# Encoder layer with attention, recurrence, memory and product-key experts

A Trainium2 kernel in Tile, and a series of changes to it. Each change is traced through the code, then its result is given.

The kernel computes one encoder layer over 1024 tokens of width 1024. `normed` and `transposed` scale the rows and lay them out as a high F32R part plus a remainder, `mm3` multiplies such pairs with three matmuls into PSUM, and the LRU, window-attention and memory-attention branches put their results in `br_d`. `merge_group` then takes the row tiles in groups of 3, 2 and 3, gates and merges the branches, and picks expert keys in `routing`. The five "d" tiles go through all experts in `dense_experts`, while `Gathers` fetches single expert rows for the three "g" tiles, issuing up to `UB` gathers ahead of the arithmetic. Tile inserts the semaphores and hands out the slots of each tag; the body of `dense_experts` stands under `tc.manual_schedule()`, where the order of the code is kept.

## The inputs

The reference program's inputs, by name, type and shape:

~~~text
x: float32 [1, 1024, 1024]
mem: float32 [1, 256, 1024]
positions: int32 [1, 1024]
g_mix: float32 [1, 1024]
g_mem: float32 [1, 1024]
w_in: float32 [1, 1024, 6400]
gate_b: float32 [1, 3072]
attn_sink: float32 [1, 6]
conv_w: float32 [1, 4, 768]
conv_b: float32 [1, 768]
lru_wr: float32 [1, 2, 6, 128, 128]
lru_br: float32 [1, 2, 768]
lru_wi: float32 [1, 2, 6, 128, 128]
lru_bi: float32 [1, 2, 768]
lru_lambda: float32 [1, 2, 768]
w_mem_kv: float32 [1, 1024, 1024]
p_attn: float32 [1, 768, 1024]
p_lru: float32 [1, 768, 1024]
p_mem: float32 [1, 512, 1024]
w_out: float32 [1, 1024, 1024]
g_ffn: float32 [1, 1024]
w_peer_q: float32 [1, 1024, 2048]
peer_sub_keys: float32 [1, 8, 2, 128, 128]
peer_u: float32 [1, 16384, 1024]
peer_v: float32 [1, 16384, 1024]
g_final: float32 [1024]
~~~

## The kernel

This version passes the check below. Parts that the changes do not touch are left out, as marked.

~~~python
from contextlib import ExitStack
import numpy as np
import concourse.bass as bass
import concourse.tile as tile
from concourse import mybir
from concourse._compat import with_exitstack
F32 = mybir.dt.float32
F32R = mybir.dt.float32r
BF = mybir.dt.bfloat16
I32 = mybir.dt.int32
U32 = mybir.dt.uint32
AF = mybir.ActivationFunctionType
OP = mybir.AluOpType
AX = mybir.AxisListType
PSUM = bass.MemoryType.PSUM
DRAM = bass.MemoryType.DRAM
T = 1024
D = 1024
DC = D // 128
NT = T // 128
M = 256
HD = 128
SCALE = HD ** -0.5
NEG = -1e30
EPS = 1e-6
NE = 16384
GROUPS = [("d", 3), ("d", 2), ("g", 3)]
HP = 3000
WB = {0: (4, 3), 1: (4, 3), 2: (4, 2)}
NHELD = 4
LO_A, LO_B, LO_U, LO_V = "PV", "P", "P", "P"
UB = 5
RB = 2
SB = 2
GQ = 4
TG = 32
CQ, CK, CV, CX, CL, CM, CG = 0, 6, 8, 10, 16, 22, 26
BOUND = []
LENS = []
# ... lines 40 to 45 left out
NCAND = _p
@with_exitstack
def encoder_layer(ctx, tc, x, mem, pos, g_mix, g_mem, w_in, gate_b, sink, conv_w, conv_b, lru_wr, lru_br,
# ... lines 49 to 55 left out
    ND = tiles.count("d")
    consts = ctx.enter_context(tc.tile_pool(name="consts", bufs=1, side="right"))
    small = ctx.enter_context(tc.tile_pool(name="small", bufs=4, side="right"))
    pes = ExitStack()
    pmm = pes.enter_context(tc.tile_pool(name="pmm", bufs=4, space=PSUM))
    ptr = pes.enter_context(tc.tile_pool(name="ptr", bufs=2, space=PSUM))
    pss = pes.enter_context(tc.tile_pool(name="pss", bufs=2, space=PSUM))
    dram = ctx.enter_context(tc.tile_pool(name="dram", bufs=1, space=DRAM))
    br_d = dram.tile([16, 128, T], F32, name="br_d")
    xn_d = dram.tile([NT, 128, D], F32, name="xn_d")
    h2_d = dram.tile([NT, 128, D], F32, name="h2_d")
    ht_d = dram.tile([2, 128, DC, T], F32, name="ht_d")
    NTG = ND * 128 // TG
    if ND:
        g_d = dram.tile([NTG, 128, 128, TG], F32, name="g_d")
    def const(name, shape, src, dt=F32, eng=None):
        t = consts.tile(shape, dt, name=name)
        (eng or nc.sync).dma_start(t, src)
        return t
    jp = consts.tile([128, 128], I32, name="jp")
    nc.gpsimd.iota(jp, pattern=[[1, 128]], base=0, channel_multiplier=-1)
    ident = consts.tile([128, 128], F32, name="ident")
    nc.vector.tensor_scalar(ident, jp, 0.0, None, op0=OP.is_equal)
    iota_f = consts.tile([128, 128], F32, name="iota_f")
    nc.gpsimd.iota(iota_f, pattern=[[1, 128]], base=0, channel_multiplier=0, allow_small_or_imprecise_dtypes=True)
    gmix = const("gmix", [128, DC], g_mix)
    gmem = const("gmem", [128, DC], g_mem)
    gffn = const("gffn", [128, DC], g_ffn_c)
    rx = consts.tile([128, NT], F32, name="rx")
    def rsqrt(v, n, pool, y=None):
        if y is None:
            y = pool.tile([128, n], F32, name="rs_y")
        t = pool.tile([128, n], F32, name="rs_t")
        nc.vector.tensor_scalar(y.bitcast(I32), v.bitcast(I32), -0.5, 1597463007.0, op0=OP.mult, op1=OP.add)
        for _ in range(3):
            nc.vector.tensor_mul(t, y, y)
            nc.vector.scalar_tensor_tensor(t, t, -0.5, v, op0=OP.mult, op1=OP.mult)
            nc.vector.scalar_tensor_tensor(y, t, 1.5, y, op0=OP.add, op1=OP.mult)
        return y
    def rms(xts, junks, pool=None, to=None):
        pool = pool or small
        n = len(xts)
        v = pool.tile([128, n], F32, name="vv")
        for k in range(n):
            nc.scalar.activation(junks[k], xts[k], AF.Square, accum_out=v[:, k:k + 1])
        nc.vector.tensor_scalar(v, v, 1.0 / D, EPS, op0=OP.mult, op1=OP.add)
        return rsqrt(v, n, pool, to)
    def mm3(ps, terms, first=True, last=True):
        n = len(terms)
        for k, (lh, ll, rh, rl) in enumerate(terms):
            s = first and k == 0
            e = last and k == n - 1
            nc.tensor.matmul(ps, lh, rh, start=s, stop=False)
            nc.tensor.matmul(ps, lh, rl, start=False, stop=False)
            nc.tensor.matmul(ps, ll, rh, start=False, stop=e)
    turn = {}
    wbufs = [2, 2]
    def split(hi, lo, raw, engines):
        nc.scalar.activation(hi, raw, AF.Copy)
        k = turn[engines] = turn.get(engines, -1) + 1
        eng = nc.gpsimd if engines[k % len(engines)] == "P" else nc.vector
        eng.tensor_sub(lo, raw, hi)
    def load_w(pool, src, engines, nc_=DC):
        raw = pool.tile([128, DC, 128], F32, name="w_raw", bufs=wbufs[0])
        nc.sync.dma_start(raw[:, :nc_], src)
        hi = pool.tile([128, DC, 128], F32R, name="w_hi", bufs=wbufs[1])
        lo = pool.tile([128, DC, 128], F32R, name="w_lo", bufs=wbufs[1])
        split(hi[:, :nc_], lo[:, :nc_], raw[:, :nc_], engines)
        return hi, lo
    def load_w256(pool, wide, src0, src1, engines):
        hi = wide.tile([128, DC, 256], F32R, name="wv_hi", bufs=1)
        lo = wide.tile([128, DC, 256], F32R, name="wv_lo", bufs=1)
        for k, src in enumerate((src0, src1)):
            raw = pool.tile([128, DC, 128], F32, name="w_raw", bufs=wbufs[0])
            nc.sync.dma_start(raw, src)
            split(hi[:, :, k * 128:(k + 1) * 128], lo[:, :, k * 128:(k + 1) * 128], raw, engines)
        return hi, lo
    def transposed(xs, gcol, hi, lo):
        n = len(xs)
        for dc in range(DC):
            p = ptr.tile([128, n, 128], F32, name="tr")
            for k in range(n):
                nc.tensor.transpose(p[:, k], xs[k][:, dc * 128:(dc + 1) * 128], ident)
            pv = p.rearrange("p a b -> p (a b)")
            nc.scalar.activation(hi[:, dc], pv, AF.Copy, scale=gcol[:, dc:dc + 1])
            nc.vector.scalar_tensor_tensor(lo[:, dc], pv, gcol[:, dc:dc + 1], hi[:, dc], op0=OP.mult,
                                           op1=OP.subtract)
    def normed(pool, srcs, to=None, have=None):
        n = len(srcs)
        xt = [pool.tile([128, D], F32, name="xin", bufs=n) for _ in srcs]
        xs = [pool.tile([128, D], F32, name="xs", bufs=n) for _ in srcs]
        for k in range(n):
            nc.sync.dma_start(xt[k], srcs[k])
        r = have if have is not None else rms(xt, xs, to=to)
        for k in range(n):
            nc.vector.tensor_scalar(xs[k], xt[k], r[:, k:k + 1], None, op0=OP.mult)
        return xs
    with ExitStack() as pa:
        ah = pa.enter_context(tc.tile_pool(name="ah", bufs=1, side="left"))
        wp = pa.enter_context(tc.tile_pool(name="wpa", bufs=2, side="left"))
        h_hi = ah.tile([128, DC, T], F32R, name="h_hi")
        h_lo = ah.tile([128, DC, T], F32R, name="h_lo")
        with tc.tile_pool(name="xa", bufs=2, side="left", reuse_waits="tile") as xa:
            for half in range(2):
                xs = normed(xa, [x[(half * 4 + k) * 128:(half * 4 + k + 1) * 128] for k in range(4)],
                            to=rx[:, half * 4:half * 4 + 4])
                hs_ = slice(half * 512, (half + 1) * 512)
                transposed(xs, gmix, h_hi[:, :, hs_], h_lo[:, :, hs_])
                nc.sync.dma_start(ht_d[0, :, :, hs_], h_hi[:, :, hs_].bitcast(F32))
                nc.sync.dma_start(ht_d[1, :, :, hs_], h_lo[:, :, hs_].bitcast(F32))
        def proj(src, evac, wide=2):
            hi, lo = load_w(wp, src, LO_A)
            for nh in range(2):
                ps = pmm.tile([128, 512], F32, name="mm")
                sl = slice(nh * 512, (nh + 1) * 512)
                mm3(ps, [(hi[:, dc], lo[:, dc], h_hi[:, dc, sl], h_lo[:, dc, sl]) for dc in range(DC)])
                evac(ps, sl)
        mk = pa.enter_context(tc.tile_pool(name="memkv", bufs=1, side="left", reuse_waits="tile"))
        km = mk.tile([128, 4, M], F32, name="km")
        vm = mk.tile([128, 2, 512], F32, name="vm")
        with tc.tile_pool(name="memx", bufs=1, side="left", reuse_waits="tile") as mp:
            m_hi = mp.tile([128, DC, M], F32R, name="m_hi")
            m_lo = mp.tile([128, DC, M], F32R, name="m_lo")
            xs = normed(mp, [mem[k * 128:(k + 1) * 128] for k in range(2)])
            transposed(xs, gmem, m_hi, m_lo)
            for h in range(4):
                hi, lo = load_w(wp, w_mem[h], LO_A)
                ps = pmm.tile([128, M], F32, name="mm")
                mm3(ps, [(hi[:, dc], lo[:, dc], m_hi[:, dc], m_lo[:, dc]) for dc in range(DC)])
                nc.scalar.activation(km[:, h], ps, AF.Copy)
            for q in range(2):
                hi, lo = load_w256(wp, mp, w_mem[4 + 2 * q], w_mem[5 + 2 * q], LO_A)
                for mb in range(2):
                    ps = pmm.tile([128, 256], F32, name="mm")
                    sl = slice(mb * 128, (mb + 1) * 128)
                    mm3(ps, [(m_hi[:, dc, sl], m_lo[:, dc, sl], hi[:, dc], lo[:, dc]) for dc in range(DC)])
                    nc.scalar.activation(vm[:, mb, q * 256:(q + 1) * 256], ps, AF.Copy)
        with tc.tile_pool(name="lru", bufs=1, side="left", reuse_waits="tile") as lp, \
                tc.tile_pool(name="lruc", bufs=1, side="left", reuse_waits="tile") as lc:
            wr = lc.tile([128, 2, 6, 128], F32, name="wr")
            nc.sync.dma_start(wr, lru_wr)
            wi = lc.tile([128, 2, 6, 128], F32, name="wi")
            nc.sync.dma_start(wi, lru_wi)
            cw = lc.tile([128, 6, 4], F32, name="cw")
            nc.sync.dma_start(cw, conv_w)
            cb = lc.tile([128, 6], F32, name="cb")
            nc.sync.dma_start(cb, conv_b)
            rb = lc.tile([128, 3, 12], F32, name="rb")
# ... lines 204 to 206 left out
            hb = lc.tile([128, 2, 12], F32, name="hb")
            nc.vector.tensor_scalar(hb, rb[:, 0:2], 0.5, None, op0=OP.mult)
            sp = lc.tile([128, 6, 12], F32, name="sp")
            nc.vector.tensor_scalar(sp[:, 0], rb[:, 2], -1.0, 0.0, op0=OP.mult, op1=OP.max)
            nc.scalar.activation(sp[:, 1], rb[:, 2], AF.Abs)
            nc.scalar.activation(sp[:, 1], sp[:, 1], AF.Exp, scale=-1.0)
            nc.vector.tensor_scalar(sp[:, 2], sp[:, 1], 2.0, None, op0=OP.add)
            nc.vector.reciprocal(sp[:, 2], sp[:, 2])
# ... lines 215 to 225 left out
            for b in range(6):
                xp = lp.tile([128, T + 3], F32, name="xp")
# ... lines 228 to 230 left out
                xc = lp.tile([128, T], F32, name="xc", bufs=2)
                nc.scalar.activation(xc, xp[:, 0:T], AF.Identity, scale=cw[:, b, 0:1], bias=cb[:, b:b + 1])
                for j in range(1, 4):
                    nc.vector.scalar_tensor_tensor(xc, xp[:, j:j + T], cw[:, b, j:j + 1], xc, op0=OP.mult, op1=OP.add)
                gl = lp.tile([128, T], F32, name="gl", bufs=2)
                proj(w_in[CL + b], lambda ps, sl: nc.scalar.activation(gl[:, sl], ps, AF.Gelu_apprx_tanh))
                hs = []
                for d in range(2):
                    c = d * 6 + b
                    tr = lp.tile([128, T], F32, name="l_r", bufs=2)
                    ti = lp.tile([128, T], F32, name="l_i", bufs=2)
                    for wt, dst, k in ((wr, tr, 0), (wi, ti, 1)):
                        for nh in range(2):
                            ps = pss.tile([128, 512], F32, name="ss")
                            sl = slice(nh * 512, (nh + 1) * 512)
                            nc.tensor.matmul(ps, wt[:, d, b], xc[:, sl], start=True, stop=True)
                            nc.scalar.activation(dst[:, sl], ps, AF.Tanh, scale=0.5, bias=hb[:, k, c:c + 1])
                    th = lp.tile([128, T], F32, name="l_t", bufs=2)
                    nc.scalar.activation(th, tr, AF.Tanh, scale=sp2[:, c:c + 1], bias=sp2[:, c:c + 1])
                    nc.scalar.activation(tr, tr, AF.Exp, scale=sp4n[:, c:c + 1], bias=sp4n[:, c:c + 1])
                    aa = lp.tile([128, T], F32, name="l_a", bufs=2)
                    nc.vector.tensor_scalar(tr, tr, 0.5, 0.5, op0=OP.mult, op1=OP.add)
# ... lines 253 to 267 left out
        aq = pa.enter_context(tc.tile_pool(name="aq", bufs=1, side="left", reuse_waits="tile"))
        qT = aq.tile([128, 8, T], F32, name="qT")
        vt = aq.tile([128, NT, 256], F32, name="vt")
        with tc.tile_pool(name="rope", bufs=1, side="left", reuse_waits="tile") as rp:
            pi = rp.tile([32, T], I32, name="pi")
            nc.sync.dma_start(pi, pos.to_broadcast([32, T]))
            cosT = rp.tile([32, T], F32, name="cosT")
            sinT = rp.tile([32, T], F32, name="sinT")
            ang = rp.tile([32, T], F32, name="ang")
            fr = rp.tile([32, 2], F32, name="fr")
# ... lines 278 to 281 left out
            n1 = rp.tile([32, T], F32, name="n1")
            n2 = rp.tile([32, T], F32, name="n2")
# ... lines 284 to 307 left out
            for h in (6, 7, 0, 1, 2, 3, 4, 5):
                def ev(ps, sl, h=h):
                    nc.scalar.activation(qT[:, h, sl], ps, AF.Copy)
                proj(w_in[CQ + h], ev)
                rot = rp.tile([32, T], F32, name="rot", bufs=2)
# ... lines 313 to 318 left out
            for t in range(NT):
                ps = pmm.tile([128, 256], F32, name="mm")
                sl = slice(t * 128, (t + 1) * 128)
                mm3(ps, [(h_hi[:, dc, sl], h_lo[:, dc, sl], hi[:, dc], lo[:, dc]) for dc in range(DC)])
                nc.scalar.activation(vt[:, t], ps, AF.Copy)
        mp = pa.enter_context(tc.tile_pool(name="mema", bufs=1, side="left", reuse_waits="tile"))
        qm = mp.tile([128, 4, T], F32, name="qm")
        for h in range(4):
            proj(w_in[CM + h], lambda ps, sl, h=h: nc.scalar.activation(qm[:, h, sl], ps, AF.Copy))
        with tc.tile_pool(name="att", bufs=2, side="left", reuse_waits="tile") as ap:
            maskb = ap.tile([128, 384], F32, name="maskb", bufs=1)
# ... lines 330 to 332 left out
            snk = ap.tile([128, 6], F32, name="snk", bufs=1)
            nc.sync.dma_start(snk, sink.to_broadcast([128, 6]))
            for n in range(NT):
                b0, b1 = max(0, n - 1), min(NT, n + 2)
                W = (b1 - b0) * 128
                off = (b0 - (n - 1)) * 128
                qs = slice(n * 128, (n + 1) * 128)
                for kv in range(2):
                    sp_ = ap.tile([128, 3, 384], F32, name="sp_")
                    for g in range(3):
                        ps = pss.tile([128, 384], F32, name="ss")
                        nc.tensor.matmul(ps[:, :W], qT[:, kv * 3 + g, qs], qT[:, 6 + kv, b0 * 128:b1 * 128],
                                         start=True, stop=True)
                        nc.vector.tensor_add(sp_[:, g, :W], ps[:, :W], maskb[:, off:off + W])
                    st = small.tile([128, 5, 3], F32, name="st")
# ... lines 348 to 353 left out
                    for g in range(3):
                        nc.scalar.activation(sp_[:, g, :W], sp_[:, g, :W], AF.Exp, scale=SCALE, bias=st[:, 1, g:g + 1],
                                             accum_out=st[:, 3, g:g + 1])
                    nc.vector.tensor_add(st[:, 3], st[:, 3], st[:, 2])
# ... lines 358 to 360 left out
                    po = pmm.tile([128, 384], F32, name="mm")
                    for s in range(b1 - b0):
                        p = ptr.tile([128, 3, 128], F32, name="tr")
                        for g in range(3):
                            nc.tensor.transpose(p[:, g], sp_[:, g, s * 128:(s + 1) * 128], ident)
                        pt = ap.tile([128, 384], F32, name="pt", bufs=3)
# ... lines 367 to 369 left out
                    ob = ap.tile([128, 3, 128], F32, name="ob")
                    nc.vector.tensor_copy(ob.rearrange("p a b -> p (a b)"), po)
                    nc.sync.dma_start(br_d[kv * 3:kv * 3 + 3, :, qs].rearrange("c p t -> p c t"), ob)
        for n in range(NT):
            qs = slice(n * 128, (n + 1) * 128)
            sm = mp.tile([128, 4, M], F32, name="sm", bufs=2)
            st = small.tile([128, 3, 4], F32, name="stm")
            for hh in range(2):
                ps = pss.tile([128, 2, M], F32, name="ss")
                for k in range(2):
                    nc.tensor.matmul(ps[:, k], qm[:, 2 * hh + k, qs], km[:, 2 * hh + k], start=True, stop=True)
                nc.vector.tensor_reduce(out=st[:, 0, 2 * hh:2 * hh + 2], in_=ps, axis=AX.X, op=OP.max)
                nc.vector.tensor_scalar(st[:, 0, 2 * hh:2 * hh + 2], st[:, 0, 2 * hh:2 * hh + 2], -SCALE, None, op0=OP.mult)
                for k in range(2):
                    h = 2 * hh + k
                    nc.scalar.activation(sm[:, h], ps[:, k], AF.Exp, scale=SCALE, bias=st[:, 0, h:h + 1],
                                         accum_out=st[:, 1, h:h + 1])
            nc.vector.reciprocal(st[:, 2], st[:, 1])
            for h in range(4):
                nc.vector.tensor_scalar(sm[:, h], sm[:, h], st[:, 2, h:h + 1], None, op0=OP.mult)
            po = pmm.tile([128, 4, 128], F32, name="mm")
            pts = []
            for mb in range(2):
                p = ptr.tile([128, 4, 128], F32, name="tr")
                for h in range(4):
                    nc.tensor.transpose(p[:, h], sm[:, h, mb * 128:(mb + 1) * 128], ident)
                pt = mp.tile([128, 4, 128], F32, name="ptm", bufs=4)
# ... lines 397 to 402 left out
            ob = mp.tile([128, 4, 128], F32, name="obm", bufs=2)
            nc.vector.tensor_copy(ob, po)
            nc.sync.dma_start(br_d[12:16, :, qs].rearrange("c p t -> p c t"), ob)
    keep = ctx.enter_context(tc.tile_pool(name="keep", bufs=1, side="right", reuse_waits="tile"))
    mkes = ExitStack()
    mk = mkes.enter_context(tc.tile_pool(name="mk", bufs=1, side="left", reuse_waits="tile"))
    grb = mk.tile([128, D], F32, name="grb")
    nc.sync.dma_start(grb, g_ffn_r.to_broadcast([128, D]))
    gbv = mk.tile([128, 24], F32, name="gbv")
    nc.sync.dma_start(gbv, gate_b)
    nc.vector.tensor_scalar(gbv, gbv, 0.5, None, op0=OP.mult)
    skt = mk.tile([128, 16, 128], F32, name="skt")
    nc.sync.dma_start(skt, subk)
    bndf = mk.tile([128, 48], F32, name="bndf")
    nc.sync.dma_start(bndf, bounds.to_broadcast([128, 48]))
    bnd = mk.tile([128, 3, 16], BF, name="bnd")
    nc.vector.tensor_copy(bnd.rearrange("p a b -> p (a b)"), bndf)
    NR = ND * 128
    h2_hi = keep.tile([128, DC, NR], F32R, name="h2_hi")
    h2_lo = keep.tile([128, DC, NR], F32R, name="h2_lo")
    route = {}
    def top_keys(rt, v1, ix, sc):
        s2 = rt.tile([128, 128], F32, name="s2", bufs=2)
        nc.vector.max(out=v1[:, 0:8], in_=sc)
        nc.vector.max_index(ix[:, 0:8], v1[:, 0:8], sc)
        nc.vector.match_replace(out=s2, in_to_replace=v1[:, 0:8], in_values=sc, imm_value=-3e38)
        nc.vector.max(out=v1[:, 8:16], in_=s2)
        nc.vector.max_index(ix[:, 8:16], v1[:, 8:16], s2)
    def routing(rt, t, v1, ix):
        ixf = rt.tile([128, 8, 2, 16], BF, name="ixf")
        nc.vector.tensor_copy(ixf.rearrange("p a b c -> p (a b) c"), ix)
        vv = v1.rearrange("p (a b) c -> p a b c", b=2)
        cand = rt.tile([128, 8, NCAND], F32, name="cand")
# ... lines 436 to 441 left out
        bv = rt.tile([128, 8, 16], F32, name="bv")
        bp = rt.tile([128, 8, 16], U32, name="bp")
        for h in range(8):
            c2 = rt.tile([128, NCAND], F32, name="c2", bufs=2)
# ... lines 446 to 450 left out
        bpf = rt.tile([128, 8, 16], BF, name="bpf")
        nc.vector.tensor_copy(bpf, bp)
        ge = rt.tile([128, 8, 16, 15], BF, name="ge")
        nc.vector.tensor_tensor(ge, bpf[:, :, :, None].to_broadcast([128, 8, 16, 15]),
                                bnd[:, 0, 0:15][:, None, None, :].to_broadcast([128, 8, 16, 15]), op=OP.is_ge)
        gx = rt.tile([128, 8, 16, 16], BF, name="gx")
        dif = rt.tile([128, 8, 15], BF, name="dif")
        nc.vector.tensor_sub(dif, ixf[:, :, 0, 1:16], ixf[:, :, 0, 0:15])
        sel = (keep if tiles[t] == "g" else mk).tile([128, 3, 128], F32, name=f"sel{t}")
# ... lines 460 to 465 left out
        nc.vector.tensor_add(fi, fi, ixf[:, :, 0, 0:1].to_broadcast([128, 8, 16]))
        nc.vector.tensor_mul(gxv, ge, bnd[:, 1, 0:15][:, None, None, :].to_broadcast([128, 8, 16, 15]))
        st = rt.tile([128, 8, 16], F32, name="stt")
        stb = rt.tile([128, 8, 16], BF, name="stb")
        nc.vector.tensor_reduce(out=st, in_=gxv, axis=AX.X, op=OP.add)
        nc.vector.tensor_sub(stb, bpf, st)
        nc.vector.tensor_tensor(gx, stb[:, :, :, None].to_broadcast([128, 8, 16, 16]),
                                bnd[:, 2][:, None, None, :].to_broadcast([128, 8, 16, 16]), op=OP.is_equal)
        nc.vector.tensor_mul(gx, gx, ixf[:, :, 1, :][:, :, None, :].to_broadcast([128, 8, 16, 16]))
        nc.vector.tensor_reduce(out=fj, in_=gx, axis=AX.X, op=OP.add)
        nc.vector.tensor_sub(gt, bv, bv[:, :, 0:1].to_broadcast([128, 8, 16]))
        nc.scalar.activation(sel[:, 2], sel[:, 2], AF.Exp)
        sm = rt.tile([128, 2, 8], F32, name="gsm")
# ... lines 479 to 482 left out
    def merge_group(gi, t0, n, kind, r0):
        N = n * 128
        reg = slice(r0 * 128, r0 * 128 + N)
        tok = slice(t0 * 128, t0 * 128 + N)
        wbufs[:] = WB[gi]
        def pool(name, bufs=1):
            return tc.tile_pool(name=name, bufs=bufs, side="left", reuse_waits="tile")
        with pool("wpb", 2) as wq, pool("mgm") as mm_:
            mg = mm_.tile([128, DC, N], F32, name="mg")
            if kind == "d":
                hh, hl = h2_hi[:, :, reg], h2_lo[:, :, reg]
            else:
                hh = mm_.tile([128, DC, N], F32R, name="hh")
                hl = mm_.tile([128, DC, N], F32R, name="hl")
            with tc.high_priority(offset=HP):
                nc.sync.dma_start(hh.bitcast(F32), ht_d[0, :, :, tok])
                nc.sync.dma_start(hl.bitcast(F32), ht_d[1, :, :, tok])
            with pool("mg1") as s1:
                for br, c0, ncx in ((1, 6, 6), (0, 0, 6), (2, 12, 4)):
                    bts = []
                    for c in range(ncx):
                        raw = s1.tile([128, N], F32, name="b_raw", bufs=2)
                        nc.sync.dma_start(raw, br_d[c0 + c, :, tok])
                        bt = s1.tile([128, 2, N], F32R, name="b_hl", bufs=7)
                        split(bt[:, 0], bt[:, 1], raw, "V")
                        bts.append(bt)
                    for f in range(DC):
                        hi, lo = load_w(wq, w_in[CG + br * 8 + f], LO_B)
                        pg = pmm.tile([128, N], F32, name="mm")
                        mm3(pg, [(hi[:, dc], lo[:, dc], hh[:, dc], hl[:, dc]) for dc in range(DC)])
                        sg = s1.tile([128, N], F32, name="sg", bufs=2)
                        nc.scalar.activation(sg, pg, AF.Tanh, scale=0.5, bias=gbv[:, br * 8 + f:br * 8 + f + 1])
                        hi, lo = load_w(wq, p_all[f, :, c0:c0 + ncx], LO_B, ncx)
                        pp = pmm.tile([128, N], F32, name="mm")
# ... lines 517 to 522 left out
            with pool("mg2") as s2:
                xn = s2.tile([128, n, D], F32, name="xn")
                for k in range(n):
                    nc.sync.dma_start(xn[:, k], x[(t0 + k) * 128:(t0 + k + 1) * 128])
                with pool("mgh") as sh:
                    mh = sh.tile([128, DC, N], F32R, name="mh")
                    ml = sh.tile([128, DC, N], F32R, name="ml")
                    for f in range(DC):
                        nc.scalar.activation(mh[:, f], mg[:, f], AF.Copy, scale=0.5)
                        nc.vector.scalar_tensor_tensor(ml[:, f], mg[:, f], 0.5, mh[:, f], op0=OP.mult, op1=OP.subtract)
                    for f in range(DC):
                        hi, lo = load_w(wq, w_out[f], LO_B)
                        ps = pmm.tile([128, N], F32, name="mm")
                        mm3(ps, [(hi[:, dc], lo[:, dc], mh[:, dc], ml[:, dc]) for dc in range(DC)])
                        ev = sh.tile([128, N], F32, name="ev", bufs=2)
                        nc.scalar.activation(ev, ps, AF.Copy)
                        p = ptr.tile([128, n, 128], F32, name="tr")
# ... lines 540 to 543 left out
                with pool("mgx") as sx:
                    xss = [sx.tile([128, D], F32, name="xs", bufs=n) for k in range(n)]
                    r = rms([xn[:, k] for k in range(n)], xss)
                    for k in range(n):
                        xs = xss[k]
                        nc.vector.tensor_scalar(xs, xn[:, k], r[:, k:k + 1], None, op0=OP.mult)
                        nc.sync.dma_start(xn_d[t0 + k], xn[:, k])
                        if kind == "g":
                            h2 = sx.tile([128, D], F32, name="h2")
                            nc.vector.tensor_mul(h2, xs, grb)
                            nc.sync.dma_start(h2_d[t0 + k], h2)
                    transposed(xss, gffn, hh, hl)
            with tc.tile_pool(name="mg3", bufs=1, side="right", reuse_waits="tile") as s3:
                v1 = [s3.tile([128, 16, 16], F32, name="v1", bufs=n) for k in range(n)]
                ix = [s3.tile([128, 16, 16], U32, name="ix", bufs=n) for k in range(n)]
                for f in range(16):
                    hi, lo = load_w(wq, w_pq[f], LO_B)
                    ps = pmm.tile([128, N], F32, name="mm")
                    mm3(ps, [(hi[:, dc], lo[:, dc], hh[:, dc], hl[:, dc]) for dc in range(DC)])
                    qp = s3.tile([128, N], F32, name="qp", bufs=2)
                    nc.scalar.activation(qp, ps, AF.Copy)
                    p = pss.tile([128, n, 128], F32, name="ss")
                    for k in range(n):
                        nc.tensor.matmul(p[:, k], qp[:, k * 128:(k + 1) * 128], skt[:, f], start=True, stop=True)
                    sc = s3.tile([128, n, 128], F32, name="sc", bufs=3)
                    nc.scalar.activation(sc, p, AF.Copy)
                    for k in range(n):
                        top_keys(s3, v1[k][:, f], ix[k][:, f], sc[:, k])
                for k in range(n):
                    routing(s3, t0 + k, v1[k], ix[k])
    gfr = keep.tile([128, D], F32, name="gfr")
    nc.sync.dma_start(gfr, g_final.to_broadcast([128, D]))
    def finish(pool, t, acc, o):
        r = rms([acc], [o], pool)
        nc.vector.scalar_tensor_tensor(o, acc, r, gfr, op0=OP.mult, op1=OP.mult)
        nc.sync.dma_start(out[t * 128:(t + 1) * 128], o)
    class Gathers:
        def __init__(self, ts):
            self.steps = [(t, ph, q) for t in ts for ph in range(2) for q in range(128)]
            self.issued = self.done = 0
            self.u, self.st = {}, {}
        def issue(self):
# ... lines 586 to 588 left out
            if t not in self.st:
                sel = route[t]
                idf = gath.tile([128, 128], F32, name="idf", bufs=1)
                nc.vector.scalar_tensor_tensor(idf, sel[:, 0], 128.0, sel[:, 1], op0=OP.mult, op1=OP.add)
                idx = gath.tile([128, 128], I32, name="idx")
                nc.vector.tensor_copy(idx, idf)
                h2 = gath.tile([128, D], F32, name="h2g", bufs=1)
                nc.sync.dma_start(h2, h2_d[t])
                ac = gath.tile([128, 128], F32, name="ac")
                self.st[t] = [idx, h2, ac, None]
            u = gath.tile([128, D], F32, name="u", bufs=UB)
            nc.gpsimd.indirect_dma_start(out=u, out_offset=None, in_=v_tab if ph else u_tab,
# ... lines 601 to 603 left out
        def op(self):
# ... lines 605 to 607 left out
            u = self.u.pop(self.done)
            idx, h2, ac, acc = self.st[t]
            if ph == 0:
                junk = gath.tile([128, D], F32, name="junk", bufs=1)
                nc.vector.tensor_tensor_reduce(out=junk, in0=u, in1=h2, scale=1.0, scalar=0.0, op0=OP.mult,
                                               op1=OP.add, accum_out=ac[:, q:q + 1])
                if q == 0:
                    acc = self.st[t][3] = gath.tile([128, D], F32, name="accg", bufs=1)
                    nc.sync.dma_start(acc, xn_d[t])
                if q == 127:
                    nc.scalar.activation(ac, ac, AF.Gelu_apprx_tanh)
            else:
                if q == 0:
                    nc.vector.tensor_mul(ac, ac, route[t][:, 2])
                nc.vector.scalar_tensor_tensor(acc, u, ac[:, q:q + 1], acc, op0=OP.mult, op1=OP.add)
                if q == 127:
                    finish(gath, t, acc, gath.tile([128, D], F32, name="junk", bufs=1))
            self.done += 1
        def run(self, n):
            for _ in range(n):
                while self.issued < min(len(self.steps), self.done + UB):
                    self.issue()
                self.op()
    def dense_gates(dp, t, d):
        sel = route[t]
        if True:
            selT = dp.tile([128, 3, 128], F32, name="selT")
            p = ptr.tile([128, 3, 128], F32, name="tr")
# ... lines 636 to 638 left out
            for g in range(128 // TG):
                gs = dp.tile([128, 128, TG], F32, name="gs", bufs=1)
                for q in range(TG // 4):
                    p = pss.tile([128, 4, 128], F32, name="ss")
                    tt = g * TG + q * 4
                    oj = dp.tile([128, 4, 128], F32, name="oj")
# ... lines 645 to 647 left out
                    for r in range(4):
                        oi = dp.tile([128, 128], F32, name="oi", bufs=6)
                        nc.vector.tensor_scalar(oi, iota_f, selT[:, 0, tt + r:tt + r + 1],
                                                selT[:, 2, tt + r:tt + r + 1], op0=OP.is_equal, op1=OP.mult)
                        nc.tensor.matmul(p[:, r], oj[:, r], oi, start=True, stop=True)
                    nc.scalar.activation(gs[:, :, q * 4:q * 4 + 4], p.rearrange("p t i -> p i t"), AF.Copy)
                nc.sync.dma_start(g_d[d * (128 // TG) + g], gs)
    def dense_experts(ga):
# ... lines 656 to 663 left out
        with tc.tile_pool(name="de", bufs=2, side="left", reuse_waits="tile") as dp, \
                tc.tile_pool(name="pacc", bufs=1, space=PSUM, reuse_waits="tile") as pacc, \
                tc.tile_pool(name="pde", bufs=2, space=PSUM, reuse_waits="tile") as pde, \
                tc.manual_schedule():
            held = {o: pacc.tile([128, 512], F32, name=f"acc{o[0]}{o[1]}") for o in hold}
            accs = dp.tile([128, ND - NHELD // 2, D], F32, name="accs", bufs=1)
# ... lines 670 to 672 left out
            def load(i):
                if i >= 128:
                    return
                if i % GQ == 0:
                    gqs[i // GQ] = dp.tile([128, NTG, GQ, TG], F32, name="gq")
                    nc.sync.dma_start(gqs[i // GQ], g_d[:, :, i:i + GQ].rearrange("g p i t -> p g i t"))
                ur[i] = dp.tile([128, DC, 128], F32, name="u_raw", bufs=RB)
                nc.sync.dma_start(ur[i], u_t[i])
            def load_v(i):
                if i >= 128:
                    return
                vr[i] = dp.tile([128, D], F32, name="v_raw", bufs=RB)
                nc.sync.dma_start(vr[i], v_tab[i * 128:(i + 1) * 128])
            def split_u(i):
                if i >= 128:
                    return
                uh = dp.tile([128, DC, 128], F32R, name="u_hi")
                ul = dp.tile([128, DC, 128], F32R, name="u_lo")
                split(uh, ul, ur.pop(i), LO_U)
                us[i] = (uh, ul)
            def split_v(i):
                if i >= 128:
                    return
                vh = dp.tile([128, D], F32R, name="v_hi", bufs=3)
                vl = dp.tile([128, D], F32R, name="v_lo", bufs=3)
                split(vh, vl, vr.pop(i), LO_V)
                vs[i] = (vh, vl)
            def up(i, a, b):
                uh, ul = us[i]
                ps = pde.tile([128, b - a], F32, name="pu")
                mm3(ps, [(uh[:, dc], ul[:, dc], h2_hi[:, dc, a:b], h2_lo[:, dc, a:b]) for dc in range(DC)])
                ge = dp.tile([128, b - a], F32, name="ge")
                nc.scalar.activation(ge, ps, AF.Gelu_apprx_tanh)
                return ge
            def gated(i, a, b, ge):
                if a == 0:
                    cs[i] = (dp.tile([128, nd], F32R, name="c_hi", bufs=2 * SB),
                             dp.tile([128, nd], F32R, name="c_lo", bufs=2 * SB))
                ch, cl = cs[i]
                gv = ge.rearrange("p (g t) -> p g t", t=TG)
                nc.vector.tensor_mul(gv, gv, gqs[i // GQ][:, a // TG:b // TG, i % GQ])
                nc.vector.tensor_copy(ch[:, a:b], ge)
                nc.vector.tensor_sub(cl[:, a:b], ge, ch[:, a:b])
            def down(i0, o):
                k, dh = o
                tk = slice(k * 128, (k + 1) * 128)
                ds_ = slice(dh * 512, (dh + 1) * 512)
                ps = held.get(o)
                if ps is None:
                    ps = pde.tile([128, 512], F32, name="pv")
# ... lines 723 to 727 left out
                ev = dp.tile([128, 512], F32, name="ev", bufs=3)
# ... lines 729 to 732 left out
            load_v(0)
            split_u(0)
            total = len(ga.steps)
            for i in range(128 + SB):
                pair = (i // SB - 1) * SB
                if i:
                    split_v(i - 1)
                if i + 1 < 128:
                    split_u(i + 1)
# ... lines 742 to 758 left out
            for k in range(ND):
                if k < NHELD // 2:
                    xt = dp.tile([128, D], F32, name="u_raw", bufs=RB)
# ... lines 762 to 766 left out
                finish(dp, dense_tiles[k], xt, dp.tile([128, D], F32, name="v_raw", bufs=RB))
    dense_tiles = [t for t in range(NT) if tiles[t] == "d"]
    t0 = 0
    d0 = 0
    dg = None
    for gi, (kind, n) in enumerate(GROUPS):
        if kind == "g":
            merge_group(gi, t0, n, kind, 0)
        else:
            merge_group(gi, t0, n, kind, d0)
            if dg is None:
                dg = mkes.enter_context(tc.tile_pool(name="dg", bufs=2, side="left", reuse_waits="tile"))
            for k in range(n):
                dense_gates(dg, t0 + k, d0 + k)
            d0 += n
        t0 += n
    gath = ctx.enter_context(tc.tile_pool(name="gath", bufs=2, side="right", reuse_waits="tile"))
    mkes.close()
    pes.close()
    dense_experts(Gathers([t for t in range(NT) if tiles[t] == "g"]))
def layout(inp):
    a = {k: np.asarray(v) for k, v in inp.items()}
    ct = np.ascontiguousarray
    def col(v):
        return ct(v.reshape(-1, 128).T)
    def wch(w, n):
        return ct(w.reshape(-1, 128, w.shape[1] // n, n).transpose(2, 1, 0, 3))
    half = 16
    inv = np.float32(500000.0) ** (-np.arange(0, 32, 2, dtype=np.float32) / np.float32(32))
    bounds = np.zeros((1, 48), np.float32)
# ... lines 797 to 800 left out
    return {
# ... lines 802 to 827 left out
        "inv_freq": ct(np.concatenate([inv, inv])[:, None].astype(np.float32)),
        "sgn": ct(np.repeat(np.array([-1, 1], np.float32), half)[:, None]),
        "bounds": bounds,
    }
_OUTS = [((T, D), "float32")]
def kernel(**inputs):
    import concourse.bacc as _bacc
    import concourse.tile as _tile
    from concourse.bass_utils import run_bass_kernel_spmd as _run
    nc = _bacc.Bacc("TRN2", target_bir_lowering=False, num_devices=1)
    arrays, args = {}, []
    for name, a in layout(inputs).items():
        arrays[f"in_{name}_dram"] = a
        args.append(nc.dram_tensor(f"in_{name}_dram", a.shape, mybir.dt.from_np(a.dtype), kind="ExternalInput").ap())
    for i, (shape, dtype) in enumerate(_OUTS):
        args.append(nc.dram_tensor(f"out_{i}_dram", shape, mybir.dt.from_np(np.dtype(dtype)), kind="ExternalOutput").ap())
    with _tile.TileContext(nc, schedule_with_timeline_sim=True) as tc:
# ... lines 845 to 848 left out
~~~

## The check

Each version is built for the chip and then run in the instruction-level simulator with its race detector on. The run must end, and the outputs must be finite and agree with the reference within bounds. A version can fail by a data race (a PSUM bank conflict among them), a semaphore race, a deadlock, NaN or inf, wrong values, a read of memory that it has not written, or a refusal by the build. The simulator fills memory that was never written with NaN and refuses most reads of bytes that still belong to an earlier tile. Tile gives a tile its slot at its first write; tiles of one tag take their slots in the order in which the code first writes them, while other ready work may be reordered; a deadlock over slots is found when the kernel is built.

## Change 1, to the kernel above

~~~diff
--- before.py
+++ after.py
@@ -494,9 +494,9 @@
             else:
                 hh = mm_.tile([128, DC, N], F32R, name="hh")
                 hl = mm_.tile([128, DC, N], F32R, name="hl")
-            with tc.high_priority(offset=HP):
-                nc.sync.dma_start(hh.bitcast(F32), ht_d[0, :, :, tok])
-                nc.sync.dma_start(hl.bitcast(F32), ht_d[1, :, :, tok])
+            with pool("mg0") as s0, tc.high_priority(offset=HP):
+                xs = normed(s0, [x[(t0 + k) * 128:(t0 + k + 1) * 128] for k in range(n)], have=rx[:, t0:t0 + n])
+                transposed(xs, gmix, hh, hl)
             with pool("mg1") as s1:
                 for br, c0, ncx in ((1, 6, 6), (0, 0, 6), (2, 12, 4)):
                     bts = []
~~~

The loads of `hh` and `hl` from `ht_d` in `merge_group` are replaced by a recomputation from `x` through `normed`, with scales taken from `rx`, and `transposed`, inside a new pool `mg0` at raised priority. Two things are to be checked: whether `rx[:, t0:t0 + n]` holds the scales of exactly these rows, and whether the raised-priority instructions can always obtain their `tr`, `xin` and `xs` slots.

`rx` is a `consts` tile with `NT` = 8 columns. In the first phase `to=rx[:, half * 4:half * 4 + 4]` reaches `rsqrt`, which writes column `half * 4 + k` from row tile `half * 4 + k`. `merge_group` runs with `t0` = 0, 3, 5 and `n` = 3, 2, 3; it loads row tile `t0 + k` and multiplies by `r[:, k:k + 1]`, which is column `t0 + k`. Rows and scales agree, and `gmix` enters through the same `transposed` that filled `h_hi` and `h_lo`.

`xin` and `xs` have `bufs=n` and receive `n` tiles each. At `n` = 3 they take 24 KiB per partition, in a pool closed before `mg1`, whose `b_raw` and `b_hl` alone take as much. `transposed` writes 8 `tr` tiles of at most 1536 bytes, one bank each, over 2 slots, and both readers of a tile precede the next tile. Raised priority leaves the order within a tag alone, so a `tr` slot is only ever held by a tile whose readers stand earlier in the code and wait for no later tile. Every wait ends.

Verdict: it passes the check.

Result: the version passed the check.

## Change 2, to the kernel above

~~~diff
--- before.py
+++ after.py
@@ -29,7 +29,7 @@
 WB = {0: (4, 3), 1: (4, 3), 2: (4, 2)}
 NHELD = 4
 LO_A, LO_B, LO_U, LO_V = "PV", "P", "P", "P"
-UB = 5
+UB = 4
 RB = 2
 SB = 2
 GQ = 4
@@ -415,7 +415,7 @@
     nc.sync.dma_start(skt, subk)
     bndf = mk.tile([128, 48], F32, name="bndf")
     nc.sync.dma_start(bndf, bounds.to_broadcast([128, 48]))
-    bnd = mk.tile([128, 3, 16], BF, name="bnd")
+    bnd = keep.tile([128, 3, 16], BF, name="bnd")
     nc.vector.tensor_copy(bnd.rearrange("p a b -> p (a b)"), bndf)
     NR = ND * 128
     h2_hi = keep.tile([128, DC, NR], F32R, name="h2_hi")
~~~

The constant `UB` goes from 5 to 4, and the tile `bnd` is allocated from pool `keep` instead of pool `mk`. Two things are to be checked: whether the look-ahead in `run` and the slot count of `u` agree at the new `UB`, and whether `keep` with `bnd` in it fits beside the pools open at the same time until the kernel ends.

`UB` sets both the limit `self.done + UB` in `run` and `bufs=UB` of `u`. At 4, steps `self.done` to `self.done + 3` are issued when `op` is called, which is 4 live tiles in 4 slots. `op` pops the oldest, and its `tensor_tensor_reduce` or `scalar_tensor_tensor` is the last reader. Then `self.done += 1` admits at most one more gather, which takes the slot that this earlier read frees. `finish` writes to `junk`, a tag of its own, so it draws on no `u` slot.

`bnd` is 3 × 16 BF values, 96 bytes per partition. While `mk` is open, it loses 96 bytes and `keep` gains 96, so their sum is unchanged during `merge_group`. From the opening of `gath` on, the `u` tag needs 4 × 4096 bytes where it needed 5 × 4096, so the extra 96 bytes in `keep` stand against 4096 saved. `bnd` is one tile of its own tag, written once from `bndf` and read in `routing`, all before `mkes.close()`. Its longer life asks for no second slot.

Verdict: it passes the check.

Result: the version passed the check.

## Change 3, to the kernel above

~~~diff
--- before.py
+++ after.py
@@ -25,7 +25,11 @@
 EPS = 1e-6
 NE = 16384
 GROUPS = [("d", 3), ("d", 2), ("g", 3)]
+ORDER = [("m", 0), ("m", 1), ("G", 0), ("G", 1), ("m", 2)]
 HP = 3000
+RH = 4
+RBUD = 7.0
+G0 = 5
 WB = {0: (4, 3), 1: (4, 3), 2: (4, 2)}
 NHELD = 4
 LO_A, LO_B, LO_U, LO_V = "PV", "P", "P", "P"
@@ -608,8 +612,7 @@
             u = self.u.pop(self.done)
             idx, h2, ac, acc = self.st[t]
             if ph == 0:
-                junk = gath.tile([128, D], F32, name="junk", bufs=1)
-                nc.vector.tensor_tensor_reduce(out=junk, in0=u, in1=h2, scale=1.0, scalar=0.0, op0=OP.mult,
+                nc.vector.tensor_tensor_reduce(out=u, in0=u, in1=h2, scale=1.0, scalar=0.0, op0=OP.mult,
                                                op1=OP.add, accum_out=ac[:, q:q + 1])
                 if q == 0:
                     acc = self.st[t][3] = gath.tile([128, D], F32, name="accg", bufs=1)
@@ -621,7 +624,7 @@
                     nc.vector.tensor_mul(ac, ac, route[t][:, 2])
                 nc.vector.scalar_tensor_tensor(acc, u, ac[:, q:q + 1], acc, op0=OP.mult, op1=OP.add)
                 if q == 127:
-                    finish(gath, t, acc, gath.tile([128, D], F32, name="junk", bufs=1))
+                    finish(gath, t, acc, h2)
             self.done += 1
         def run(self, n):
             for _ in range(n):
~~~

Four unused constants are added, `tensor_tensor_reduce` writes its product over `u` instead of `junk`, and `finish` takes `h2` as its output tile. Two things are to be checked: whether the product written over `u` is read by nothing later, and whether the single `h2g` slot is still owned by tile `t` when `finish` uses it, given the steps that `run` issues ahead.

In `op`, `u = self.u.pop(self.done)` removes the tile from the table, and in phase 0 `tensor_tensor_reduce` is its only reader. Nothing reads the product written over `u`; the sum goes to `ac`.

`h2g` has `bufs=1`, and one tile takes steps 0 to 255. `finish(gath, t, acc, h2)` comes in the `op` of step 255. `run` issues while `self.issued` is below `self.done + UB`, so at `self.done` = 252 it issues step 256, the next tile's first. That puts `nc.sync.dma_start(h2, h2_d[t])` on the sync queue; four `op` calls on, `finish` puts `nc.sync.dma_start(out[t * 128:(t + 1) * 128], o)`, with `o` the old `h2`, behind it.

`tc.manual_schedule()` keeps that order, and the Trainium skill's page on DMA has the issuing sequencer wait before it dispatches. The load waits for the one `h2g` slot, the slot for the store that reads it, and the store stands behind the load. Step 256 never gets its `h2`, so steps 256 to 260 keep all 5 `u` slots and step 261 finds none.

Verdict: it deadlocks.

Result: the version deadlocked.

~~~text
DeadlockException: Deadlock detected!
Tile h2g_21812 (needed by I-21813, InstDMACopy from kernel.py::600) is waiting for a slot of tag 'h2g' (without tag= or offset=, a tile's tag is its name) of pool 'gath' (bufs=1); all of that tag's slots are held by h2g_15676.
Tile u_21870 (needed by I-21873, InstDMACopy from kernel.py::604) is waiting for a slot of tag 'u' (without tag= or offset=, a tile's tag is its name) of pool 'gath' (bufs=5); all of that tag's slots are held by u_21815, u_21825, u_21833, u_21839, u_21862.
Tile ev_21978 (needed by I-21979, InstActivation from kernel.py::732) is waiting for a slot of tag 'ev' (without tag= or offset=, a tile's tag is its name) of pool 'de' (bufs=3); all of that tag's slots are held by ev_21806, ev_21954, ev_21969.
[cut]
~~~

## Change 4, to the kernel above

~~~diff
--- before.py
+++ after.py
@@ -159,10 +159,7 @@
             for half in range(2):
                 xs = normed(xa, [x[(half * 4 + k) * 128:(half * 4 + k + 1) * 128] for k in range(4)],
                             to=rx[:, half * 4:half * 4 + 4])
-                hs_ = slice(half * 512, (half + 1) * 512)
-                transposed(xs, gmix, h_hi[:, :, hs_], h_lo[:, :, hs_])
-                nc.sync.dma_start(ht_d[0, :, :, hs_], h_hi[:, :, hs_].bitcast(F32))
-                nc.sync.dma_start(ht_d[1, :, :, hs_], h_lo[:, :, hs_].bitcast(F32))
+                transposed(xs, gmix, h_hi[:, :, half * 512:(half + 1) * 512], h_lo[:, :, half * 512:(half + 1) * 512])
         def proj(src, evac, wide=2):
             hi, lo = load_w(wp, src, LO_A)
             for nh in range(2):
~~~

The two stores of `h_hi` and `h_lo` into `ht_d` are removed, and the slice `hs_` is written out in the call of `transposed`. Two things are to be checked: whether every byte of `ht_d` that `merge_group` loads into `hh` and `hl` has been written, and whether the written-out slices cover the same columns of `h_hi` and `h_lo` in both halves.

`ht_d` is a DRAM tile of `[2, 128, DC, T]`, and declaring it writes nothing. The two removed lines stored `h_hi` into plane 0 and `h_lo` into plane 1, 512 columns per half, which made up all 1024 columns. `merge_group` still starts each group with `nc.sync.dma_start(hh.bitcast(F32), ht_d[0, :, :, tok])` and the same for `hl` from plane 1. For the first group `t0` = 0 and `n` = 3, so `tok` is columns 0 to 383; the later groups read 384 to 639 and 640 to 1023. No store stands in front of these loads, so each element they fetch was never written. The simulator holds NaN there.

The written-out slices are columns 0 to 511 for `half` = 0 and 512 to 1023 for `half` = 1, in both `h_hi` and `h_lo`, exactly what `hs_` named. The branches computed from `h_hi` are therefore intact. The break comes at the first load of `hh`, whose NaN would go through `mm3` into `pg` and every gate.

Verdict: it produces NaN or inf.

Result: the version produced NaN or inf.

~~~text
NonfiniteError: ht_d_75 has 393216 nan elements, 100%
~~~

## Change 5, to the kernel above

~~~diff
--- before.py
+++ after.py
@@ -608,8 +608,7 @@
             u = self.u.pop(self.done)
             idx, h2, ac, acc = self.st[t]
             if ph == 0:
-                junk = gath.tile([128, D], F32, name="junk", bufs=1)
-                nc.vector.tensor_tensor_reduce(out=junk, in0=u, in1=h2, scale=1.0, scalar=0.0, op0=OP.mult,
+                nc.vector.tensor_tensor_reduce(out=u, in0=u, in1=h2, scale=1.0, scalar=0.0, op0=OP.mult,
                                                op1=OP.add, accum_out=ac[:, q:q + 1])
                 if q == 0:
                     acc = self.st[t][3] = gath.tile([128, D], F32, name="accg", bufs=1)
@@ -621,7 +620,7 @@
                     nc.vector.tensor_mul(ac, ac, route[t][:, 2])
                 nc.vector.scalar_tensor_tensor(acc, u, ac[:, q:q + 1], acc, op0=OP.mult, op1=OP.add)
                 if q == 127:
-                    finish(gath, t, acc, gath.tile([128, D], F32, name="junk", bufs=1))
+                    finish(gath, t, acc, gath.tile([128, D], F32, name="u", bufs=UB))
             self.done += 1
         def run(self, n):
             for _ in range(n):
~~~

The tile `junk` goes: `tensor_tensor_reduce` writes its product over `u`, and `finish` gets a fresh tile of tag `u` as its output. Two things are to be checked: whether the extra `u` tile can get a slot while the gathers that `run` issued ahead hold theirs, and whether `tensor_tensor_reduce` may write over its own input `u` without altering the sum in `ac`.

Before the `op` of step 255, `run` has issued up to `self.done + UB` = 260, so steps 255 to 259 hold the 5 `u` slots. That `op` reads step 255's tile in `scalar_tensor_tensor`, its last use, and then asks for one more `u` tile for `finish`. The slot just released serves it, leaving 256 to 259 plus this tile: 5 again. Step 260's gather, issued next, waits at most until `finish` has stored its tile with `nc.sync.dma_start(out[t * 128:(t + 1) * 128], o)`. Everything that store needs stands earlier in the code. The next tile's `h2` load ahead of it on the sync queue finds `h2g` free since step 127, so no circle closes.

`tensor_tensor_reduce` has `out=u` and `in0=u` with the same pattern in fp32. By the Trainium skill's page on VectorE perf modes, two fp32 tensor inputs run at one element per cycle, so an element is read before its own position is overwritten. `accum_out` adds the products themselves, and `h2` is untouched, so `ac` is unaltered. Nothing reads `u` after that.

Verdict: it passes the check.

Result: the version passed the check.

## Change 6, on top of change 5

~~~diff
--- before.py
+++ after.py
@@ -620,7 +620,7 @@
                     nc.vector.tensor_mul(ac, ac, route[t][:, 2])
                 nc.vector.scalar_tensor_tensor(acc, u, ac[:, q:q + 1], acc, op0=OP.mult, op1=OP.add)
                 if q == 127:
-                    finish(gath, t, acc, gath.tile([128, D], F32, name="u", bufs=UB))
+                    finish(gath, t, acc, h2)
             self.done += 1
         def run(self, n):
             for _ in range(n):
~~~

The output tile that the gather path passes to `finish` becomes `h2`, loaded earlier for the same `t`, instead of a fresh tile of tag `u`. Two things are to be checked: whether the one `h2g` slot stays with tile `t` until `finish` is done, given that `issue` runs ahead into the next tile, and whether no reader needs the old contents of `h2` by then.

A gather tile takes 256 steps: phase 0 is 0 to 127, phase 1 is 128 to 255. In the version it starts from, `h2` is last read at step 127; here `finish` also writes it and stores it out at step 255. `run` keeps `self.issued` up to `UB` = 5 past `self.done`, so `issue` reaches step 256 at `self.done` = 252, with the `op` calls of steps 252 to 255 still to come. For the new tile it asks for another `h2g` tile, `bufs=1`, and puts its load on `nc.sync`.

Under `tc.manual_schedule()` the sync queue then holds that load first and the store of `finish` behind it. The load needs the single slot. The slot is released only once the store has read the old `h2`. The store cannot pass the load. Step 256's `tensor_tensor_reduce` therefore never has its `in1`, steps 256 to 260 fill the 5 `u` slots, and step 261 waits as well.

The old contents are no obstacle: their last reader is step 127's `tensor_tensor_reduce`, 128 steps before `finish`. The slot alone closes the circle.

Verdict: it deadlocks.

Result: the version deadlocked.

~~~text
DeadlockException: Deadlock detected!
Tile h2g_21812 (needed by I-21813, InstDMACopy from kernel.py::596) is waiting for a slot of tag 'h2g' (without tag= or offset=, a tile's tag is its name) of pool 'gath' (bufs=1); all of that tag's slots are held by h2g_15676.
Tile u_21870 (needed by I-21873, InstDMACopy from kernel.py::600) is waiting for a slot of tag 'u' (without tag= or offset=, a tile's tag is its name) of pool 'gath' (bufs=5); all of that tag's slots are held by u_21815, u_21825, u_21833, u_21839, u_21862.
Tile ev_21978 (needed by I-21979, InstActivation from kernel.py::728) is waiting for a slot of tag 'ev' (without tag= or offset=, a tile's tag is its name) of pool 'de' (bufs=3); all of that tag's slots are held by ev_21806, ev_21954, ev_21969.
[cut]
~~~
